# A change to a kernel

A Trainium2 kernel in Tile for eight cores. Each change is traced through the code before it is run; then its result is given, and at the end why.

## The inputs

From the reference program:

~~~python
D_MODEL = 1024
BATCH = 1
SEQ = 1024
DEPTH = 1
SSD_D_INNER = 1024
SSD_HEAD_DIM = 64
SSD_HEADS = SSD_D_INNER // SSD_HEAD_DIM
SSD_GROUPS = 2
SSD_D_STATE = 128
SSD_CONV = 4
SSD_CHUNK = 128
SSD_CONV_DIM = SSD_D_INNER + 2 * SSD_GROUPS * SSD_D_STATE
SSD_NORM_EPS = 1e-5
DA_HEADS = 8
DA_HEAD_DIM = 64
DA_WIDTH = DA_HEADS * 2 * DA_HEAD_DIM
ROPE_THETA = 500000.0
ROPE_DIM = DA_HEAD_DIM // 4
Q_BLOCK = 128
SUBLN_EPS = 1e-5
D_FF = 2816
FFN_CONV = 3
N_BRANCH = 2
NORM_EPS = 1e-6
IN_SPLITS = (
    SSD_D_INNER,
    SSD_D_INNER + SSD_CONV_DIM,
    SSD_D_INNER + SSD_CONV_DIM + SSD_HEADS,
    SSD_D_INNER + SSD_CONV_DIM + SSD_HEADS + DA_WIDTH,
    SSD_D_INNER + SSD_CONV_DIM + SSD_HEADS + 2 * DA_WIDTH,
    SSD_D_INNER + SSD_CONV_DIM + SSD_HEADS + 3 * DA_WIDTH,
)
IN_WIDTH = SSD_D_INNER + SSD_CONV_DIM + SSD_HEADS + 3 * DA_WIDTH + N_BRANCH * D_MODEL
kernel_name = 'hybrid_ssd_diffattn_gated_convffn'
~~~

The reference program's inputs, by name, type and shape, before any split over the cores:

~~~text
x: bfloat16 [1, 1024, 1024]
c: bfloat16 [1, 1024]
w_ada: bfloat16 [1, 1024, 6144]
b_ada: bfloat16 [1, 6144]
pre_norm1_w: bfloat16 [1, 1024]
w_in: bfloat16 [1, 1024, 7696]
conv_ssd_w: bfloat16 [1, 4, 1536]
conv_ssd_b: bfloat16 [1, 1536]
dt_bias: bfloat16 [1, 16]
a_log: bfloat16 [1, 16]
d_skip: bfloat16 [1, 16]
ssd_norm_w: bfloat16 [1, 1024]
w_ssd_o: bfloat16 [1, 1024, 1024]
lambda_q1: bfloat16 [1, 64]
lambda_k1: bfloat16 [1, 64]
lambda_q2: bfloat16 [1, 64]
lambda_k2: bfloat16 [1, 64]
subln_w: bfloat16 [1, 128]
w_attn_o: bfloat16 [1, 1024, 1024]
w_out: bfloat16 [1, 1024, 1024]
post_norm1_w: bfloat16 [1, 1024]
pre_norm2_w: bfloat16 [1, 1024]
w_up: bfloat16 [1, 1024, 5632]
conv_ffn_w: bfloat16 [1, 3, 5632]
conv_ffn_b: bfloat16 [1, 5632]
w_down: bfloat16 [1, 2816, 1024]
post_norm2_w: bfloat16 [1, 1024]
~~~

## The kernel

This version passes the check below. Parts that the changes do not touch are left out, as marked.

~~~python
import numpy as np
import ml_dtypes
import concourse.bass as bass
import concourse.tile as tile
from concourse import mybir
AF = mybir.ActivationFunctionType
ALU = mybir.AluOpType
BF = mybir.dt.bfloat16
F32 = mybir.dt.float32
AX = mybir.AxisListType.X
ALL = [list(range(8))]
NEG = -1.0e30
def input_shard_spec():
    return {}
def _const_bf():
    p = np.arange(128)
    ident = np.eye(128)
    u = (p[:, None] <= p[None, :]).astype(np.float32)
    sl = (p[:, None] > p[None, :]).astype(np.float32)
    mq = np.where(p[None, :] > p[:, None], NEG, 0.0)
    mk = np.where(p[:, None] > p[None, :], NEG, 0.0)
    ones = np.ones((128, 128))
    return np.concatenate([ident, u, sl, mq, mk, ones], axis=1).astype(ml_dtypes.bfloat16)
def _const_q():
    p = np.zeros((128, 128))
    for s in range(2):
        for j in range(8):
            p[64 * s + 8 + j, 64 * s + j] = -1.0
# ... lines 29 to 33 left out
    for s in range(2):
        for j in range(2):
            co[64 * s + 8 * j:64 * s + 8 * j + 8] = np.cos(ang)
            si[64 * s + 8 * j:64 * s + 8 * j + 8] = np.sin(ang)
    return np.concatenate([p, co, si], axis=1).astype(ml_dtypes.bfloat16)
def kernel(tc, ins, outs):
    nc = tc.nc
    V, S, G, T, Y = nc.vector, nc.scalar, nc.gpsimd, nc.tensor, nc.sync
    out = outs[0]
    pid = nc.partition_id()
    def dep(inst, on):
        tc.add_manual_dep(
            inst.ins, on.ins.name,
            mybir.DependencyInfo(mybir.DependencyClass.Sync, mybir.DependencyReason.DATA),
            reason="stream")
    chain = []
    def stream(out_ap, in_ap, depth=3):
        i = Y.dma_start(out=out_ap, in_=in_ap)
        if len(chain) >= depth:
            dep(i, chain[-depth])
        chain.append(i)
        return i
    with tc.sbuf_pool(name="c", bufs=1) as cp, tc.sbuf_pool(name="w", bufs=1) as wp, \
            tc.sbuf_pool(name="t", bufs=2) as tp, tc.psum_pool(name="ps", bufs=3) as pp:
        def ps(shape, dt=F32, name="ps"):
            return pp.tile(shape, dt, tag="ps", name=name, bufs=3)
        def ps2(name="S"):
            return pp.tile([128, 1024], F32, tag="S", name=name, bufs=2)
        TAGS = {"qb": ("pT", 4), "qr": ("pT", 4), "b512": ("pT", 4), "jk5": ("jk", 2)}
        def tt(shape, dt, name, bufs=2):
            tag, bufs = TAGS.get(name, (name, bufs))
            return tp.tile(shape, dt, tag=tag, name=name, bufs=bufs)
        R2 = 54 * 1024
        PR = R2
        P2 = PR + 32 * 1024
        HR = P2 + 40 * 1024
        def at(shape, dt, name, off):
            return wp.tile(shape, dt, name=name, offset=off)
# ... lines 72 to 80 left out
        wao = at([128, 8, 1024], BF, "wao", PR + 16384)
        wout = at([128, 8, 1024], BF, "wout", 0)
        slots = [16384 + 4096 * i for i in range(9)] + [P2 + 4096 * i for i in range(10)] + [PR + 4096 * i for i in range(8)]
        slots += [4096 * i for i in range(4)] + [16384, 20480]
        wup = [at([128, 8, 256], BF, f"wup{i}", slots[i]) for i in range(22)]
        wdn = [at([128, 2, 1024], BF, f"wdn{i}", slots[22 + i]) for i in range(11)]
        og = at([128, 8, 1024], BF, "og", 24576)
        hTo = at([128, 8, 131], BF, "hTo", 43072)
        dgx = [at([128, 128], BF, f"dg{i}", 45184 + 256 * i) for i in range(7)] + [cp.tile([128, 128], BF, name="dg7")]
# ... lines 90 to 113 left out
        hT = at([128, 8, 1027], BF, "hT", HR)
        x1 = at([128, 1024], F32, "x1", HR)
        yn = at([128, 8, 128], BF, "yn", HR + 4096)
        ms_ = at([128, 8, 128], BF, "ms_", HR + 6144)
        mT = at([128, 8, 128], BF, "mT", HR + 8192)
        x1b = at([128, 8, 128], BF, "x1b", HR + 10240)
        tb = at([128, 1024], BF, "tb", HR + 4096)
        hT2 = at([128, 8, 130], BF, "hT2", HR + 12288)
        x2 = at([128, 1024], BF, "x2", HR + 14368)
        w_ada = ins["w_ada"][0]
        w_in = ins["w_in"][0]
        w_up = ins["w_up"][0]
        xd_ = ins["x"][0]
        def kp(ap):
            return ap.rearrange("(k p) n -> p k n", p=128)
        def r128(v):
            return v.rearrange("(k p) -> k p", p=128)
        t1 = cp.tile([106, 128], BF, name="t1")
        S.dma_start(out=t1[0:8, :], in_=r128(ins["c"][0]))
        xo = cp.tile([128, 1024], BF, name="xo")
        stream(xo[:], xd_[bass.ds(pid * 128, 128), :])
        cb = cp.tile([128, 768], BF, name="cb")
        S.dma_start(out=cb[:], in_=nc.inline_tensor(_const_bf(), name="cbf")[:, :])
        IDN, U, SL, MQ, MK, ONE = [cb[:, 128 * i:128 * i + 128] for i in range(6)]
        S.dma_start(out=t1[16:24, :], in_=r128(ins["pre_norm2_w"][0]))
        S.dma_start(out=t1[8:16, :], in_=r128(ins["pre_norm1_w"][0]))
        S.dma_start(out=t1[24:72, :], in_=r128(ins["b_ada"][0]))
        stream(ada1[:], kp(w_ada[:, bass.ds(pid * 256, 256)]))
        for i in range(8):
            stream(xt[i][:], xd_[128 * i:128 * i + 128, :], 4)
        for j, o in enumerate((2576, 3600)):
            stream(wqkv[:, :, 128 * j:128 * j + 128], kp(w_in[:, bass.ds(pid * 128 + o, 128)]))
        pq_ = cp.tile([128, 128], BF, name="pq_")
        cqd = nc.inline_tensor(_const_q(), name="cqd")
        Y.dma_start(out=pq_[:], in_=cqd[:, 0:128])
        stream(cq[:], cqd[:, 128:2176])
        stream(wqkv[:, :, 256:384], kp(w_in[:, bass.ds(pid * 128 + 4624, 128)]))
        stream(wqkv[:, :, 384:386], kp(w_in[:, bass.ds(pid * 2 + 2560, 2)]))
        stream(wbc[:], kp(w_in[:, 2048:2560]))
        stream(wxs[:], kp(w_in[:, bass.ds(pid * 128 + 1024, 128)]))
        stream(ada2[:], kp(w_ada[:, bass.ds(pid * 512 + 2048, 512)]))
        stream(wz[:], kp(w_in[:, bass.ds(pid * 128, 128)]))
        for j, o in enumerate((5648, 6672)):
            stream(wg[:, :, 128 * j:128 * j + 128], kp(w_in[:, bass.ds(pid * 128 + o, 128)]))
        def ld(w, n, depth=2):
            for q in range(4):
                stream(w[:, 2 * q:2 * q + 2, :], kp(ins[n][0][256 * q:256 * q + 256, :]), depth)
        def ld_up(i, depth=2):
            o = 256 * (i // 2) + 2816 * (i % 2)
            stream(wup[i][:], kp(w_up[:, o:o + 256]), depth)
        def ld_dn(i):
            stream(wdn[i][:], kp(ins["w_down"][0][256 * i:256 * i + 256, :]))
        ld(wso, "w_ssd_o")
        ld(wao, "w_attn_o")
        nhalf = cp.tile([128, 8], F32, name="nhalf")
        V.memset(nhalf[:], -0.5)
        def rsqrt(dst, src, scale, eps, name):
            n = src.shape[-1]
            tmp = tt([128, n], F32, "rs" + name)
            V.tensor_scalar(tmp[:], src, scale, eps, ALU.mult, ALU.add)
            G.tensor_tensor(dst, tmp[:], nhalf[:, 0:n], ALU.pow)
        pc = ps([128, 8], BF)
        T.transpose(pc[:], t1[0:8, :], IDN[0:8, 0:8])
        ct = cp.tile([128, 8], F32, name="ct")
        V.tensor_copy(ct[:], pc[:])
        cth = cp.tile([128, 8], F32, name="cth")
        S.activation(cth[:], ct[:], AF.Tanh, scale=0.5)
        csl = cp.tile([128, 8], BF, name="csl")
        V.scalar_tensor_tensor(csl[:], cth[:], 1.0, ct[:], ALU.add, ALU.mult)
        def modvec(wt, nb, name, extra=None):
            nt = nb + (extra is not None)
            ms = cp.tile([128, nt], F32, name="ms" + name)
            if extra is not None:
                extra(ms[:, nb:nt])
            pm = ps([128, nb])
            for j in range(nb):
                for k in range(8):
                    T.matmul(pm[:, j:j + 1], lhsT=wt[:, k, 128 * j:128 * j + 128], rhs=csl[:, k:k + 1], start=k == 0, stop=k == 7)
            V.tensor_scalar(ms[:, 0:nb], pm[:], 0.5, None, ALU.mult)
            mg = cp.tile([128, 8, nt], F32, name="mg" + name)
            with tc.collective(replica_groups=ALL, shared_outs=[mg[:]], sems=1) as cc:
                inc = cc.remote_dma_broadcast_einops(mg[:], ms[:], remote_sem=cc.sems[0], repeat="R p f -> S p R f")
                cc.wait_inc(cc.sems[0], inc, acquire=[mg[:]])
            return mg
        def own_scale(dst):
            ssx = cp.tile([128, 1], F32, name="ssx")
            jk = tt([128, 1024], BF, "jk")
            S.activation(jk[:], xo[:], AF.Square, accum_out=ssx[:])
            rsqrt(dst, ssx[:], 1.0 / 1024, 1e-6, "x")
        m1 = modvec(ada1, 2, "1", own_scale)
        pt0 = ps([128, 72], BF)
        T.transpose(pt0[:], t1[0:72, :], IDN[0:72, 0:72])
        PT0 = cp.tile([128, 72], F32, name="PT0")
# ... lines 207 to 211 left out
        sh1 = cp.tile([128, 8], F32, name="sh1")
        A1 = cp.tile([128, 8], F32, name="A1")
# ... lines 214 to 220 left out
        for g in range(2):
            for k in range(8):
                if k % 4 == 0:
                    big = ps2()
                px = big[:, 512 * (k % 2):512 * (k % 2) + 512] if k % 4 < 2 else ps([128, 512])
                for i in range(4):
                    T.matmul(px[:, 128 * i:128 * i + 128], lhsT=xt[4 * g + i][:, 128 * k:128 * k + 128], rhs=dgx[4 * g + i][:], start=True, stop=True)
                dst = hT[:, k, 3 + 512 * g:3 + 512 * g + 512]
                if k % 2 == 0:
                    S.activation(dst, px[:, 0:512], AF.Identity, bias=sh1[:, k:k + 1], scale=A1[:, k:k + 1])
                else:
                    V.tensor_scalar(dst, px[:, 0:512], A1[:, k:k + 1], sh1[:, k:k + 1], ALU.mult, ALU.add)
        def rows(dst, src):
            dep(G.dma_start(out=dst, in_=src), first_dg)
        rows(t1[72:76, :], r128(ins["conv_ssd_b"][0, 1024:1536]))
        for j in range(4):
            rows(t1[76 + 4 * j:80 + 4 * j, :], r128(ins["conv_ssd_w"][0, j, 1024:1536]))
        rows(t1[92:93, :], ins["conv_ssd_b"][:, bass.ds(pid * 128, 128)])
        rows(t1[93:97, :], ins["conv_ssd_w"][0, :, bass.ds(pid * 128, 128)])
        rows(t1[97:105, :], r128(ins["ssd_norm_w"][0]))
        rows(t1[105:106, :], ins["subln_w"][:, :])
        lamv = cp.tile([128, 4, 64], BF, name="lamv")
        for j, n in enumerate(("lambda_q1", "lambda_k1", "lambda_q2", "lambda_k2")):
            rows(lamv[:, j, :], ins[n][0, :].partition_broadcast(128))
        dtv = cp.tile([128, 2, 2], BF, name="dtv")
        rows(dtv[:, 0, :], ins["dt_bias"][0, bass.ds(pid * 2, 2)].partition_broadcast(128))
        rows(dtv[:, 1, :], ins["a_log"][0, bass.ds(pid * 2, 2)].partition_broadcast(128))
        dsk = cp.tile([128, 1], BF, name="dsk")
        for h in range(2):
            rows(dsk[64 * h:64 * h + 64, :], ins["d_skip"][0, bass.ds(pid * 2 + h, 1)].partition_broadcast(64))
        pn_w = cp.tile([16, 128], BF, name="pn_w")
        rows(pn_w[0:8, :], r128(ins["post_norm1_w"][0]))
        rows(pn_w[8:16, :], r128(ins["post_norm2_w"][0]))
        t2 = cp.tile([88, 128], BF, name="t2")
        t3 = cp.tile([88, 128], BF, name="t3")
# ... lines 256 to 261 left out
        PT1 = cp.tile([128, 106], F32, name="PT1")
        V.tensor_copy(PT1[:], pt[:])
        hw = cp.tile([128, 25], F32, name="hw")
# ... lines 265 to 271 left out
        def qk_proj(j, g):
            p_ = ps2()
            for k in range(8):
                T.matmul(p_[:, 0:512], lhsT=wqkv[:, k, 128 * j:128 * j + 128], rhs=hT[:, k, 3 + 512 * g:515 + 512 * g], start=k == 0, stop=k == 7)
            qb = tt([128, 512], BF, "qb")
            S.activation(qb[:], p_[:, 0:512], AF.Copy, scale=0.125 if j == 0 else 1.0)
            return qb
        def qk_rot(j, g, qb):
            dst = (qT, kT)[j]
            sl_ = slice(512 * g, 512 * g + 512)
            p2_ = ps([128, 512])
            T.matmul(p2_[:], lhsT=pq_[:], rhs=qb[:], start=True, stop=True)
            qr = tt([128, 512], BF, "qr")
            V.tensor_tensor(qr[:], p2_[:], cq[:, 1024 + 512 * g:1536 + 512 * g], ALU.mult)
            V.tensor_tensor(dst[:, sl_], qb[:], cq[:, sl_], ALU.mult)
            V.tensor_tensor(dst[:, sl_], dst[:, sl_], qr[:], ALU.add)
        dtr = cp.tile([128, 8, 2], F32, name="dtr")
        def v_tiles(i0, n):
            p_ = ps([128, 3, 130])
            for i in range(n):
                for k in range(8):
                    t0 = 3 + 128 * (i0 + i)
                    T.matmul(p_[:, i, :], lhsT=hT[:, k, t0:t0 + 128], rhs=wqkv[:, k, 256:386], start=k == 0, stop=k == 7)
            S.copy(va[:, i0:i0 + n, :], p_[:, 0:n, 0:128])
            V.tensor_copy(dtr[:, i0:i0 + n, :], p_[:, 0:n, 128:130])
        V.memset(xr[:, 0:3], 0.0)
        def xs_half(g):
            px = ps([128, 512])
            for k in range(8):
                T.matmul(px[:], lhsT=wxs[:, k, :], rhs=hT[:, k, 3 + 512 * g:515 + 512 * g], start=k == 0, stop=k == 7)
            S.copy(xr[:, 3 + 512 * g:515 + 512 * g], px[:])
        def xs_conv(g):
            px = ps([128, 512])
            sl_ = slice(512 * g, 512 * g + 512)
            for tap in range(4):
                T.matmul(px[:], lhsT=cdg[:, 16 + tap, :], rhs=xr[:, tap + 512 * g:tap + 512 * g + 512], start=tap == 0, stop=tap == 3)
            S.activation(xth[:, sl_], px[:], AF.Tanh, bias=hw[:, 20:21])
            S.activation(xc[:, sl_], px[:], AF.Identity, bias=hw[:, 20:21])
            V.scalar_tensor_tensor(xsT[:, sl_], xth[:, sl_], 1.0, xc[:, sl_], ALU.add, ALU.mult)
        def a2a(dst, src, st=None):
            with tc.collective(replica_groups=ALL, shared_outs=[dst], sems=1, stream=st) as cc:
                inc = cc.remote_dma_broadcast_einops(dst, src, remote_sem=cc.sems[0], rearrange="R p S f -> S p R f")
                cc.wait_inc(cc.sems[0], inc, acquire=[dst])
        q0 = qk_proj(0, 0)
        k0 = qk_proj(1, 0)
# ... lines 317 to 323 left out
        bct = cp.tile([128, 4, 128], BF, name="bct")
        bcs = cp.tile([128, 4, 128], BF, name="bcs")
        def bc_proj(b2):
            pb = ps([128, 2, 131])
            for j in range(2):
                b = 2 * b2 + j
                for k in range(8):
                    T.matmul(pb[:, j, :], lhsT=wbc[:, k, 128 * b:128 * b + 128], rhs=hTo[:, k, :], start=k == 0, stop=k == 7)
            S.copy(bcr[:, 2 * b2:2 * b2 + 2, :], pb[:])
        def bc_conv():
            pb = ps([128, 4, 128])
            for b in range(4):
                for tap in range(4):
                    T.matmul(pb[:, b, :], lhsT=cdg[:, 4 * b + tap, :], rhs=bcr[:, b, tap:tap + 128], start=tap == 0, stop=tap == 3)
            for b in range(4):
                if b % 2 == 0:
                    S.activation(bcx[:, b, :], pb[:, b, :], AF.Identity, bias=hw[:, b:b + 1])
                else:
                    V.tensor_scalar(bcx[:, b, :], pb[:, b, :], hw[:, b:b + 1], None, ALU.add)
        def bc_send():
            S.activation(bct[:], bcx[:], AF.Tanh)
            V.scalar_tensor_tensor(bcs[:].rearrange("p a b -> p (a b)"), bct[:].rearrange("p a b -> p (a b)"), 1.0, bcx[:].rearrange("p a b -> p (a b)"), ALU.add, ALU.mult)
            for g in range(2):
                for j in range(2):
                    V.tensor_copy(bsend[:, 4 * g:4 * g + 4, j, :], bcs[:, g + 2 * j, :].unsqueeze(1).to_broadcast([128, 4, 128]))
        def bc_send2():
            pbt = ps([128, 2, 128], BF)
            for g in range(2):
                T.transpose(pbt[:, g, :], bcs[:, g, :], IDN)
            for g in range(2):
                S.copy(bsend[:, 4 * g:4 * g + 4, 2, :], pbt[:, g, :].unsqueeze(1).to_broadcast([128, 4, 128]))
            a2a(brecv[:].rearrange("p r a b -> p r (a b)"), bsend[:].rearrange("p r a b -> p r (a b)"))
        lj = cp.tile([128, 64], F32, name="lj")
        ls = cp.tile([128, 2], F32, name="ls")
        for j in range(2):
            V.scalar_tensor_tensor(lj[:], lamv[:, 2 * j, :], 1.0, lamv[:, 2 * j + 1, :], ALU.mult, ALU.mult, accum_out=ls[:, j:j + 1])
        le = cp.tile([128, 2], F32, name="le")
        S.activation(le[:], ls[:], AF.Exp)
        lamc = cp.tile([128, 2], F32, name="lamc")
        V.memset(lamc[:, 0:1], 1.0)
        V.scalar_tensor_tensor(lamc[:, 1:2], le[:, 1:2], -0.2, le[:, 0:1], ALU.add, ALU.subtract)
        av = cp.tile([128, 2], F32, name="av")
        S.activation(av[:], dtv[:, 1, :], AF.Exp)
        sub8 = cp.tile([128, 1], F32, name="sub8")
        V.tensor_scalar(sub8[:], PT1[:, 105:106], 0.8, None, ALU.mult)
        asend = cp.tile([128, 8, 128], BF, name="asend")
        att = {}
        def a1(i):
            cols = 128 * (i + 1)
            pS = [ps2(), ps2()]
            for lo in range(0, cols, 512):
                hi = min(cols, lo + 512)
                for s in range(2):
                    first = T.matmul(pS[s][:, lo:hi], lhsT=qT[64 * s:64 * s + 64, 128 * i:128 * i + 128], rhs=kT[64 * s:64 * s + 64, lo:hi], start=True, stop=hi != cols)
            for s in range(2):
                T.matmul(pS[s][:, cols - 128:cols], lhsT=IDN, rhs=MQ, start=False, stop=True)
            nm = tt([128, 2], F32, "nm")
            att["S", i] = (pS, nm)
            return first
        def a2max(i, s):
            pS, nm = att["S", i]
            V.reduce_max(nm[:, s:s + 1], pS[s][:, 0:128 * (i + 1)], axis=AX, negate=True)
        def a2exp(i):
            pS, nm = att["S", i]
            cols = 128 * (i + 1)
            sm = tt([128, 2], F32, "sm")
            pr = [tt([128, 1024], BF, "P", 4) for _ in range(2)]
            for s in range(2):
                S.activation(pr[s][:, 0:cols], pS[s][:, 0:cols], AF.Exp, bias=nm[:, s:s + 1], accum_out=sm[:, s:s + 1])
            att["P", i] = (pr, sm)
        def a3(i):
            pr, sm = att["P", i]
            rc = tt([128, 2], F32, "rc")
            V.reciprocal(rc[:], sm[:])
            V.tensor_tensor(rc[:], rc[:], lamc[:], ALU.mult)
            dg = tt([128, 2, 128], BF, "dga")
            for s in range(2):
                V.tensor_scalar(dg[:, s, :], IDN, rc[:, s:s + 1], None, ALU.mult)
            att["P", i] = (pr, dg)
        def c1(i):
            pr, dg = att["P", i]
            pbs = []
            for b0 in range(0, i + 1, 4):
                nb = min(4, i + 1 - b0)
                pt_ = ps([128, 4, 128])
                for j in range(b0, b0 + nb):
                    for s in range(2):
                        T.matmul(pt_[:, j - b0, :], lhsT=pr[s][:, 128 * j:128 * j + 128], rhs=dg[:, s, :], start=s == 0, stop=s == 1)
                pb_ = tt([128, 4, 128], BF, "pT", 4)
                S.copy(pb_[:, 0:nb, :], pt_[:, 0:nb, :])
                pbs.append((b0, nb, pb_))
            att["T", i] = pbs
        po = pp.tile([128, 4, 128], F32, tag="o", name="po", bufs=1)
        def c2(i):
            for b0, nb, pb_ in att["T", i]:
                for j in range(b0, b0 + nb):
                    T.matmul(po[:, i % 2, :], lhsT=pb_[:, j - b0, :], rhs=va[:, j, :], start=j == 0, stop=j == i)
            oq = tt([128, 128], BF, "oq")
            so = tt([128, 1], F32, "so")
            S.activation(oq[:], po[:, i % 2, :], AF.Square, accum_out=so[:])
            att["O", i] = (po, so)
        def c3(i):
            po, so = att["O", i]
            ro = tt([128, 1], F32, "ro")
            rsqrt(ro[:], so[:], 1.0 / 128, 1e-5, "o")
            att["R", i] = ro
        def c4(i):
            obb = tt([128, 128], BF, "obb")
            S.activation(obb[:], att["O", i][0][:, i % 2, :], AF.Copy, scale=att["R", i][:])
            att["B", i] = obb
        def d1(i):
            pt2 = ps([128, 128], BF)
            tr = T.transpose(pt2[:], att["B", i][:], IDN)
            S.activation(asend[:, i, :], pt2[:], AF.Copy, scale=sub8[:])
            return tr
        dt = cp.tile([128, 8, 2], F32, name="dt")
        la = cp.tile([128, 8, 2], F32, name="la")
        de = cp.tile([128, 2, 8, 2], F32, name="de")
        pv = [cp.tile([128, 128], F32, name=f"pv{j}") for j in range(3)]
        dD = cp.tile([128, 128], BF, name="dD")
        dskf = cp.tile([128, 1], F32, name="dskf")
        yrecv = cp.tile([128, 8, 128], BF, name="yrecv")
        grecv = cp.tile([128, 8, 2, 128], BF, name="grecv")
        GB = cp.tile([128, 2, 1024], BF, name="GB")
        CF = cp.tile([128, 4, 44], F32, name="CF")
        A2 = cp.tile([128, 8], F32, name="A2")
        mod2 = cp.tile([128, 32], F32, name="mod2")
        sh2 = mod2[:, 8:16]
        def f_dt1():
            dtb = dtv[:, 0, :].unsqueeze(1).to_broadcast([128, 8, 2])
            V.tensor_tensor(dt[:], dtr[:], dtb, ALU.add)
            S.activation(dt[:], dt[:], AF.Softplus)
        lab = cp.tile([128, 8, 2], BF, name="lab")
        def f_dt2():
            V.scalar_tensor_tensor(la[:], dt[:], -1.0, av[:].unsqueeze(1).to_broadcast([128, 8, 2]), ALU.mult, ALU.mult)
            V.tensor_copy(lab[:], la[:])
            for g in range(2):
                G.tensor_tensor(laU[:, 4 * g:4 * g + 4], U.unsqueeze(1).unsqueeze(1).to_broadcast([128, 4, 2, 128]), lab[:, 4 * g:4 * g + 4].unsqueeze(3).to_broadcast([128, 4, 2, 128]), ALU.mult)
        def f_pd():
            pd = ps([128, 32])
            labf = lab[:].rearrange("p c h -> p (c h)")
            T.matmul(pd[:, 0:16], lhsT=SL, rhs=labf, start=True, stop=True)
            T.matmul(pd[:, 16:32], lhsT=ONE, rhs=labf, start=True, stop=True)
            S.activation(de[:].rearrange("p a c h -> p (a c h)"), pd[:], AF.Exp)
        def f_xs2():
            V.tensor_copy(dskf[:], dsk[:])
            V.tensor_scalar(dD[:], IDN, dskf[:], None, ALU.mult)
        def f_z(g):
            pz = ps([128, 512])
            for k in range(8):
                T.matmul(pz[:], lhsT=wz[:, k, :], rhs=hT[:, k, 3 + 512 * g:515 + 512 * g], start=k == 0, stop=k == 7)
            zt = tt([128, 512], F32, "f512", 3)
            S.activation(zt[:], pz[:], AF.Tanh, scale=0.5)
            V.scalar_tensor_tensor(sz[:, 512 * g:512 * g + 512], zt[:], 1.0, pz[:], ALU.add, ALU.mult)
        def f_ea():
            for g in range(2):
                pe = ps([128, 4, 128])
                for h in range(2):
                    T.matmul(pe[64 * h:64 * h + 64, :, :], lhsT=ONE[:, 0:64], rhs=laU[:, 4 * g:4 * g + 4, h, :], start=True, stop=True)
                S.activation(eaT[:, 512 * g:512 * g + 512].rearrange("p (c t) -> p c t", c=4), pe[:], AF.Exp)
        def f_dec(h):
            for g in range(2):
                pe = ps([128, 4, 128])
                T.matmul(pe[:], lhsT=SL, rhs=laU[:, 4 * g:4 * g + 4, h, :], start=True, stop=True)
                S.activation(dec[:, h, 4 * g:4 * g + 4, :], pe[:], AF.Exp)
        def f_xt():
            pxt = ps([128, 8, 128], BF)
            for c in range(8):
                T.transpose(pxt[:, c, :], xsT[:, 128 * c:128 * c + 128], IDN)
            V.tensor_tensor(xdt[:], pxt[:].rearrange("p c (h d) -> p (c h) d", h=2), dt[:].rearrange("p c h -> p (c h)").unsqueeze(2).to_broadcast([128, 16, 64]), ALU.mult)
            V.tensor_tensor(xde[:], xdt[:], de[:, 0].rearrange("p c h -> p (c h)").unsqueeze(2).to_broadcast([128, 16, 64]), ALU.mult)
        def f_cb():
            for g in range(2):
                pcb = ps([128, 4, 128])
                for c in range(4):
                    T.matmul(pcb[:, c, :], lhsT=brecv[:, 4 * g + c, 0, :], rhs=brecv[:, 4 * g + c, 1, :], start=True, stop=True)
                V.tensor_tensor(cbm[:, 4 * g:4 * g + 4, :], pcb[:], U.unsqueeze(1).to_broadcast([128, 4, 128]), ALU.mult)
        def f_wt():
            for h in range(2):
                V.tensor_tensor(dec[:, h], cbm[:], dec[:, h], ALU.mult)
        def f_state():
            V.memset(pvb[:, 0, :], 0.0)
            for g in range(2):
                pst = ps([128, 4, 128])
                for c in range(4):
                    cc_ = 4 * g + c
                    if cc_ == 7:
                        continue
                    T.matmul(pst[:, c, :], lhsT=brecv[:, cc_, 2, :], rhs=xde[:, 2 * cc_:2 * cc_ + 2, :].rearrange("p h d -> p (h d)"), start=True, stop=True)
                for c in range(4):
                    cc_ = 4 * g + c
                    if cc_ == 7:
                        continue
                    new, old = pv[(cc_ + 1) % 3], pv[cc_ % 3]
                    if cc_ == 0:
                        V.tensor_copy(new[:], pst[:, c, :])
                    else:
                        for h in range(2):
                            V.scalar_tensor_tensor(new[:, 64 * h:64 * h + 64], old[:, 64 * h:64 * h + 64], de[:, 1, cc_, h:h + 1], pst[:, c, 64 * h:64 * h + 64], ALU.mult, ALU.add)
                    G.tensor_copy(pvb[:, cc_ + 1, :], new[:])
        def f_y(g):
            p1 = ps([128, 512])
            p2 = ps([128, 512])
            T.matmul(p1[:], lhsT=dD[:], rhs=xsT[:, 512 * g:512 * g + 512], start=True, stop=False)
            for c in range(4):
                cc_ = 4 * g + c
                for h in range(2):
                    T.matmul(p1[64 * h:64 * h + 64, 128 * c:128 * c + 128], lhsT=xdt[:, 2 * cc_ + h, :], rhs=dec[:, h, cc_, :], start=False, stop=c == 3)
                T.matmul(p2[:, 128 * c:128 * c + 128], lhsT=pvb[:, cc_, :], rhs=brecv[:, cc_, 1, :], start=True, stop=True)
            ya = tt([128, 512], F32, "f512", 3)
            V.tensor_tensor(ya[:], p2[:], eaT[:, 512 * g:512 * g + 512], ALU.mult)
            V.tensor_tensor(ya[:], ya[:], p1[:], ALU.add)
            V.scalar_tensor_tensor(ysend[:, 4 * g:4 * g + 4, :].rearrange("p a b -> p (a b)"), ya[:], 0.5, sz[:, 512 * g:512 * g + 512], ALU.mult, ALU.mult)
            if g == 1:
                a2a(yrecv[:], ysend[:], "y")
        def f_gate(a, g):
            pg = ps([128, 512])
            for k in range(8):
                T.matmul(pg[:], lhsT=wg[:, k, 128 * a:128 * a + 128], rhs=hT[:, k, 3 + 512 * g:515 + 512 * g], start=k == 0, stop=k == 7)
            S.activation(gsend[:, 4 * g:4 * g + 4, a, :], pg[:].rearrange("p (r t) -> p r t", r=4), AF.Tanh, scale=0.5)
            if a == 1 and g == 1:
                a2a(grecv[:].rearrange("p r a t -> p r (a t)"), gsend[:].rearrange("p r a t -> p r (a t)"), "g")
        def f_gb():
            m2 = att["m2"][:].rearrange("p r j -> p (r j)")
            V.tensor_tensor(mod2[:], m2, PT1[:, 40:72], ALU.add)
            V.scalar_tensor_tensor(A2[:], mod2[:, 16:24], 1.0, PT1[:, 16:24], ALU.add, ALU.mult)
            ppn = ps([128, 16], BF)
            T.transpose(ppn[:], pn_w[:], IDN[0:16, 0:16])
            g12 = cp.tile([128, 16], BF, name="g12")
            V.scalar_tensor_tensor(g12[:, 0:8], mod2[:, 0:8], 32.0, ppn[:, 0:8], ALU.mult, ALU.mult)
            V.scalar_tensor_tensor(g12[:, 8:16], mod2[:, 24:32], 32.0, ppn[:, 8:16], ALU.mult, ALU.mult)
            pgr = ps([16, 128], BF)
            T.transpose(pgr[:], g12[:], IDN)
            gr = cp.tile([16, 128], BF, name="gr")
            V.tensor_copy(gr[:], pgr[:])
            for a in range(2):
                for hf in range(2):
                    pgb = ps([128, 512])
                    for c in range(4):
                        j = 8 * a + 4 * hf + c
                        T.matmul(pgb[:, 128 * c:128 * c + 128], lhsT=IDN[0:16, j:j + 1].to_broadcast([16, 128]), rhs=gr[:], start=True, stop=True)
                    S.copy(GB[:, a, 512 * hf:512 * hf + 512], pgb[:])
            for j, t_ in enumerate((t2, t3)):
                pcf = ps([128, 88], BF)
                T.transpose(pcf[:], t_[:], IDN[0:88, 0:88])
                V.tensor_copy(CF[:, 2 * j:2 * j + 2, :].rearrange("p a b -> p (a b)"), pcf[:])
        def scale_wso():
            for r in range(8):
                i = V.tensor_scalar(wso[:, r, :], wso[:, r, :], PT1[:, 97 + r:98 + r], None, ALU.mult)
                nosync(i, firsts[-1])
        def f_yn():
            y2 = tt([128, 8, 128], BF, "jk")
            V.tensor_tensor(y2[:], yrecv[:], yrecv[:], ALU.mult)
            pss = ps([128, 2])
            for g in range(2):
                for r in range(4):
                    T.matmul(pss[:, g:g + 1], lhsT=y2[:, 4 * g + r, :], rhs=ONE[:, 0:1], start=r == 0, stop=r == 3)
            yrs = tt([128, 2], F32, "yrs")
            rsqrt(yrs[:], pss[:], 1.0 / 512, 1e-5, "y")
            dgy = tt([128, 2, 128], BF, "dga")
            py = ps([128, 2, 128])
            for g in range(2):
                V.tensor_scalar(dgy[:, g, :], IDN, yrs[:, g:g + 1], None, ALU.mult)
                T.matmul(py[:, g, :], lhsT=ONE, rhs=dgy[:, g, :], start=True, stop=True)
            pyb = tt([128, 2, 128], BF, "dga")
            S.copy(pyb[:], py[:])
            for g in range(2):
                gp = att["gp", g] = (x1b if g else yn)
                V.tensor_tensor(gp[:], grecv[:, :, 0, :], pyb[:, g, :].unsqueeze(1).to_broadcast([128, 8, 128]), ALU.mult)
        def f_so(hf):
            pz = att["pz", hf] = ps2()
            for g in range(2):
                for c in range(4):
                    for r in range(4 * g, 4 * g + 4):
                        last = T.matmul(pz[:, 512 * g + 128 * c:512 * g + 128 * c + 128], lhsT=wso[:, r, 512 * hf + 128 * c:512 * hf + 128 * c + 128], rhs=yrecv[:, r, :], start=r == 4 * g, stop=r == 4 * g + 3)
            return last
        def f_ms(hf):
            pz = att["pz", hf]
            hs_ = slice(4 * hf, 4 * hf + 4)
            ab = [tt([128, 4, 128], BF, "b512") for _ in range(2)]
            for g in range(2):
                V.tensor_tensor(ab[g][:], pz[:, 512 * g:512 * g + 512].rearrange("p (a b) -> p a b", a=4), att["gp", g][:, hs_, :], ALU.mult)
            V.tensor_tensor(ms_[:, hs_, :], ab[0][:], ab[1][:], ALU.add)
        def f_mod2():
            att["m2"] = modvec(ada2, 4, "2")
            ld(wout, "w_out")
            for i in range(4):
                ld_up(i)
        order = list(range(7, -1, -1))
        hto = lambda: V.tensor_copy(hTo[:], hT[:, :, bass.ds(pid * 128, 131)])
        def f_early(lo, hi):
            for i in range(lo, hi):
                ld_up(i, 2 if i < 9 else 1)
        f1 = [[lambda: v_tiles(3, 3), lambda: v_tiles(6, 2), hto],
              [lambda: bc_proj(0), lambda: bc_proj(1), f_dt1],
              [bc_conv, f_dt2, lambda: xs_conv(0)],
              [lambda: xs_conv(1), f_xs2, f_pd, f_ea, lambda: f_dec(0)],
              [lambda: f_dec(1), f_xt, f_cb],
              [f_state, f_wt, f_gb],
              [lambda: f_y(0)],
              []]
        f2 = [[lambda: xs_half(0)],
              [lambda: xs_half(1), f_mod2],
              [bc_send, lambda: f_z(0), bc_send2],
              [lambda: f_z(1), lambda: f_gate(0, 0)],
              [lambda: f_gate(0, 1), lambda: f_gate(1, 0), lambda: f_gate(1, 1), lambda: f_early(4, 9)],
              [scale_wso],
              [lambda: f_y(1)],
              []]
        def nosync(inst, on):
            tc.add_manual_dep(
                inst.ins, on.ins.name,
                mybir.DependencyInfo(mybir.DependencyClass.NoSync, mybir.DependencyReason.DATA),
                reason="order")
        def warm(n, after):
            for _ in range(n):
                nosync(T.matmul(po[:, 2:4, :], lhsT=IDN, rhs=cb[:, 0:256], start=True, stop=True), after)
        gwarm = cp.tile([128, 1], F32, name="gwarm")
        firsts = []
        for t_ in range(9):
            cur = order[t_] if t_ < 8 else None
            p1_ = order[t_ - 1] if t_ >= 1 else None
            p2_ = order[t_ - 2] if t_ >= 2 else None
            if cur is not None:
                firsts.append(a1(cur))
                a2max(cur, 0)
                a2max(cur, 1)
# ... lines 651 to 654 left out
            if cur is not None:
                for f in f1[t_]:
                    f()
            if p1_ is not None:
                c2(p1_)
            if cur is not None:
                for f in f2[t_]:
                    f()
            if p1_ is not None:
                c3(p1_)
            if cur is not None:
                a3(cur)
                c1(cur)
        c4(order[7])
        lastd = d1(order[7])
        warm(8, lastd)
        S.activation(gwarm[:], asend[:, 0, 0:1], AF.Gelu_apprx_tanh)
        sxx = cp.tile([128, 1], F32, name="sxx")
        jks = tt([128, 1024], BF, "jk")
        S.activation(jks[:], xo[:], AF.Square, accum_out=sxx[:])
        arecv = cp.tile([128, 8, 128], BF, name="arecv")
        a2a(arecv[:], asend[:], "a")
        V.tensor_scalar(grecv[:], grecv[:], 0.5, 0.5, ALU.mult, ALU.add)
        f_yn()
        f_so(0)
        f_so(1)
        f_ms(0)
        f_ms(1)
        pm = ps2()
        first = None
        p_as = []
        for hf in range(2):
            p_a = ps([128, 4, 128])
            for c in range(4):
                for r in range(8):
                    i = T.matmul(p_a[:, c, :], lhsT=wao[:, r, 512 * hf + 128 * c:512 * hf + 128 * c + 128], rhs=arecv[:, r, :], start=r == 0, stop=r == 7)
                    first = first or i
            mb = tt([128, 4, 128], BF, "b512")
            gsl = slice(4 * hf, 4 * hf + 4)
            V.tensor_tensor(mb[:], p_a[:], grecv[:, gsl, 1, :], ALU.mult)
            V.tensor_tensor(mT[:, gsl, :], mb[:], ms_[:, gsl, :], ALU.add)
        for r, h2 in [(r, h2) for r in range(4) for h2 in range(2)] + [(r, h2) for h2 in range(2) for r in range(4, 8)]:
            last = T.matmul(pm[:, 512 * h2:512 * h2 + 512], lhsT=mT[:, r, :], rhs=wout[:, r, 512 * h2:512 * h2 + 512], start=r == 0, stop=r == 7)
        warm(22, last)
        for j in range(11):
            for i in (2 * j, 2 * j + 1):
                if i >= 9:
                    ld_up(i, 3)
                    if i == 9:
                        dep(chain[-1], first)
            if j < 9:
                ld_dn(j)
        st = tt([128, 2], F32, "stm")
        stt_ = tt([128, 2], F32, "stt")
        stx = tt([128, 2], F32, "stx")
        H = [slice(0, 512), slice(512, 1024)]
        for hf in range(2):
            jk = tt([128, 512], BF, "jk5")
            S.activation(jk[:], pm[:, H[hf]], AF.Square, accum_out=st[:, hf:hf + 1])
            V.tensor_tensor(tb[:, H[hf]], pm[:, H[hf]], GB[:, 0, H[hf]], ALU.mult)
            if hf == 1:
                smm = tt([128, 1], F32, "smm")
                V.tensor_scalar(smm[:], st[:, 0:1], st[:, 1:2], 1024e-6, ALU.add, ALU.add)
                rm = tt([128, 1], F32, "rm")
                G.tensor_tensor(rm[:], smm[:], nhalf[:, 0:1], ALU.pow)
            jx = tt([128, 512], BF, "jx")
            V.scalar_tensor_tensor(jx[:], tb[:, H[hf]], 2.0, xo[:, H[hf]], ALU.mult, ALU.mult, accum_out=stx[:, hf:hf + 1])
            jk = tt([128, 512], BF, "jk5")
            S.activation(jk[:], tb[:, H[hf]], AF.Square, accum_out=stt_[:, hf:hf + 1])
        rm32 = tt([128, 1], F32, "rm32")
        V.tensor_scalar(rm32[:], rm[:], 32.0, None, ALU.mult)
        sv = tt([128, 4], F32, "sv")
        V.tensor_tensor(sv[:, 0:1], stx[:, 0:1], stx[:, 1:2], ALU.add)
        V.tensor_tensor(sv[:, 1:2], stt_[:, 0:1], stt_[:, 1:2], ALU.add)
        V.scalar_tensor_tensor(sv[:, 2:3], sv[:, 1:2], rm[:], sv[:, 0:1], ALU.mult, ALU.add)
        V.scalar_tensor_tensor(sv[:, 3:4], sv[:, 2:3], rm[:], sxx[:], ALU.mult, ALU.add)
        sm2 = tt([128, 1], F32, "smh")
        V.tensor_scalar(sm2[:], sv[:, 3:4], 0.0, 1024e-6, ALU.max, ALU.add)
        r2 = tt([128, 1], F32, "rh")
        G.tensor_tensor(r2[:], sm2[:], nhalf[:, 0:1], ALU.pow)
        dg2 = cp.tile([128, 2, 128], BF, name="dg2")
        V.tensor_scalar(dg2[:, 0, :], IDN, r2[:], 32.0, ALU.mult, ALU.mult)
        V.tensor_scalar(dg2[:, 1, :], IDN, r2[:], rm32[:], ALU.mult, ALU.mult)
        for hf in range(2):
            ph = ps([128, 4, 128])
            for c in range(4):
                k = 4 * hf + c
                T.matmul(ph[:, c, :], lhsT=xo[:, 128 * k:128 * k + 128], rhs=dg2[:, 0, :], start=True, stop=False)
                T.matmul(ph[:, c, :], lhsT=tb[:, 128 * k:128 * k + 128], rhs=dg2[:, 1, :], start=False, stop=True)
            for c in range(4):
                k = 4 * hf + c
                if hf == 0:
                    S.activation(hT2[:, k, 2:130], ph[:, c, :], AF.Identity, bias=sh2[:, k:k + 1], scale=A2[:, k:k + 1])
                else:
                    hT2i = V.tensor_scalar(hT2[:, k, 2:130], ph[:, c, :], A2[:, k:k + 1], sh2[:, k:k + 1], ALU.mult, ALU.add)
        for hf in range(2):
            sl_ = slice(512 * hf, 512 * hf + 512)
            nosync(V.scalar_tensor_tensor(x1[:, sl_], tb[:, sl_], rm[:], xo[:, sl_], ALU.mult, ALU.add), hT2i)
        hs = cp.tile([128, 8, 2], BF, name="hs")
        V.tensor_copy(hs[:], hT2[:, :, 128:130])
        hal = cp.tile([128, 9, 16], BF, name="hal")
        V.memset(hal[:, 0, :], 0.0)
        hsf = hs[:].rearrange("p k t -> p (k t)")
        with tc.collective(replica_groups=ALL, shared_outs=[hal[:, 1:9, :]], sems=1) as cc:
            inc = cc.remote_dma_broadcast_einops(hal[:, 1:9, :], hsf, remote_sem=cc.sems[0], repeat="R p f -> S p R f")
            cc.wait_inc(cc.sems[0], inc, acquire=[hal[:, 1:9, :]])
        px = ps2()
        pdn = ps2()
        pus = {}
        def up(b):
            pu = pus[b] = ps([128, 2, 130]) if b < 3 else px[:, 512 * (b - 3):512 * (b - 3) + 260].rearrange("p (a t) -> p a t", a=2)
            for a in range(2):
                wt = wup[2 * (b // 2) + a]
                for k in range(8):
                    T.matmul(pu[:, a, 2:130], lhsT=wt[:, k, 128 * (b % 2):128 * (b % 2) + 128], rhs=hT2[:, k, 2:130], start=k == 0, stop=k == 7)
        def up_halo(b):
            pu = pus[b]
            for a in range(2):
                wt = wup[2 * (b // 2) + a]
                for k in range(8):
                    T.matmul(pu[:, a, 0:2], lhsT=wt[:, k, 128 * (b % 2):128 * (b % 2) + 128], rhs=hT2[:, k, 0:2], start=k == 0, stop=k == 7)
        def up_all(b):
            pu = pus[b] = ps([128, 2, 130])
            for a in range(2):
                wt = wup[2 * (b // 2) + a]
                for k in range(8):
                    T.matmul(pu[:, a, :], lhsT=wt[:, k, 128 * (b % 2):128 * (b % 2) + 128], rhs=hT2[:, k, :], start=k == 0, stop=k == 7)
        def conv(b):
            pu = pus[b]
            cv = tt([128, 2, 128], F32, "cv", 3)
            for a in range(2):
                n = 22 * a + b
                S.activation(cv[:, a, :], pu[:, a, 2:130], AF.Identity, bias=CF[:, 3, n:n + 1], scale=CF[:, 2, n:n + 1])
                V.scalar_tensor_tensor(cv[:, a, :], pu[:, a, 1:129], CF[:, 1, n:n + 1], cv[:, a, :], ALU.mult, ALU.add)
                V.scalar_tensor_tensor(cv[:, a, :], pu[:, a, 0:128], CF[:, 0, n:n + 1], cv[:, a, :], ALU.mult, ALU.add)
            ge = tt([128, 128], F32, "ge", 3)
            S.activation(ge[:], cv[:, 0, :], AF.Gelu_apprx_tanh)
            G.tensor_tensor(fT[:, b, :], ge[:], cv[:, 1, :], ALU.mult)
        def down(b):
            for hf in range(2):
                T.matmul(pdn[:, 512 * hf:512 * hf + 512], lhsT=fT[:, b, :], rhs=wdn[b // 2][:, b % 2, 512 * hf:512 * hf + 512], start=b == 0, stop=b == 21)
        for b in range(5):
            up(b)
        V.tensor_copy(hT2[:, :, 0:2], hal[:, bass.ds(pid, 1), :].rearrange("p o (k t) -> p (o k) t", k=8))
        for b in range(5):
            up_halo(b)
            conv(b)
        ld_dn(9)
        ld_dn(10)
        for b in range(5, 22):
            up_all(b)
            conv(b)
            down(b - 5)
        for b in range(17, 22):
            down(b)
        st = tt([128, 2], F32, "stf")
        xas = []
        for hf in range(2):
            jk = tt([128, 512], BF, "jk5")
            S.activation(jk[:], pdn[:, H[hf]], AF.Square, accum_out=st[:, hf:hf + 1])
            xa = tt([128, 512], F32, "f512", 3)
            if hf:
                sm = tt([128, 1], F32, "smf")
                V.tensor_scalar(sm[:], st[:, 0:1], st[:, 1:2], 1024e-6, ALU.add, ALU.add)
                rf = tt([128, 1], F32, "rf")
                G.tensor_tensor(rf[:], sm[:], nhalf[:, 0:1], ALU.pow)
            V.tensor_tensor(xa[:], pdn[:, H[hf]], GB[:, 1, H[hf]], ALU.mult)
            xas.append(xa)
        for hf in range(2):
            sl_ = slice(512 * hf, 512 * hf + 512)
            V.scalar_tensor_tensor(x2[:, sl_], xas[hf][:], rf[:], x1[:, sl_], ALU.mult, ALU.add)
        with tc.collective(replica_groups=ALL, shared_outs=[og[:]], sems=1) as cc:
            inc = cc.remote_dma_broadcast_einops(og[:], x2[:], remote_sem=cc.sems[0], repeat="R p f -> S p R f")
            cc.wait_inc(cc.sems[0], inc, acquire=[og[:]])
        Y.dma_start(out=out[0].rearrange("(r p) f -> p r f", p=128), in_=og[:])
~~~

## The check

Each version is built for the chip and then run in the instruction-level simulator with its race detector on. The run must end, and the outputs must be finite and agree with the reference within bounds. A version can fail by a data race, a semaphore race, a deadlock, NaN or inf, wrong values, a read of memory that it has not written, or a refusal by the build. The simulator fills memory that was never written with NaN and refuses most reads of bytes that still belong to an earlier tile. Tile gives a tile its slot at its first write; tiles of one tag take their slots in the order in which the code first writes them, while other ready work may be reordered; a deadlock over slots is found when the kernel is built.

## Change 1, to the kernel above

~~~diff
--- before.py
+++ after.py
@@ -2,6 +2,8 @@
 import ml_dtypes
 import concourse.bass as bass
 import concourse.tile as tile
+from concourse.libnrt import PhysicalAddress, logical_to_physical_core_id
+from concourse.kernels.custom_comms.operand import get_peer_info
 from concourse import mybir
 AF = mybir.ActivationFunctionType
 ALU = mybir.AluOpType
@@ -10,6 +12,13 @@
 AX = mybir.AxisListType.X
 ALL = [list(range(8))]
 NEG = -1.0e30
+def core_address(arm, rank):
+    logical = arm.logical - arm.logical % 8 + rank
+    return PhysicalAddress.from_phys(logical_to_physical_core_id(logical, arm.node_id_4), node_id=arm.node_id_4)
+def route(arm):
+    return get_peer_info(arm.pa, core_address(arm, 0))
+def arrivals(arm):
+    return sum(bin(get_peer_info(core_address(arm, r), arm.pa).peer_dma_mask).count("1") for r in range(1, 8))
 def input_shard_spec():
     return {}
 def _const_bf():
@@ -566,14 +575,14 @@
             for j, t_ in enumerate((t2, t3)):
                 pcf = ps([128, 88], BF)
                 T.transpose(pcf[:], t_[:], IDN[0:88, 0:88])
-                V.tensor_copy(CF[:, 2 * j:2 * j + 2, :].rearrange("p a b -> p (a b)"), pcf[:])
+                att["cf"] = V.tensor_copy(CF[:, 2 * j:2 * j + 2, :].rearrange("p a b -> p (a b)"), pcf[:])
         def scale_wso():
             for r in range(8):
                 i = V.tensor_scalar(wso[:, r, :], wso[:, r, :], PT1[:, 97 + r:98 + r], None, ALU.mult)
-                nosync(i, firsts[-1])
+                nosync(i, att["cf"])
         def f_yn():
             y2 = tt([128, 8, 128], BF, "jk")
-            V.tensor_tensor(y2[:], yrecv[:], yrecv[:], ALU.mult)
+            att["y2"] = V.tensor_tensor(y2[:], yrecv[:], yrecv[:], ALU.mult)
             pss = ps([128, 2])
             for g in range(2):
                 for r in range(4):
@@ -619,16 +628,16 @@
               [bc_conv, f_dt2, lambda: xs_conv(0)],
               [lambda: xs_conv(1), f_xs2, f_pd, f_ea, lambda: f_dec(0)],
               [lambda: f_dec(1), f_xt, f_cb],
-              [f_state, f_wt, f_gb],
               [lambda: f_y(0)],
+              [scale_wso],
               []]
         f2 = [[lambda: xs_half(0)],
               [lambda: xs_half(1), f_mod2],
               [bc_send, lambda: f_z(0), bc_send2],
               [lambda: f_z(1), lambda: f_gate(0, 0)],
-              [lambda: f_gate(0, 1), lambda: f_gate(1, 0), lambda: f_gate(1, 1), lambda: f_early(4, 9)],
-              [scale_wso],
-              [lambda: f_y(1)],
+              [lambda: f_gate(0, 1), f_state, f_wt, lambda: f_gate(1, 0), lambda: f_gate(1, 1), lambda: f_early(4, 9)],
+              [lambda: f_y(1), f_gb],
+              [],
               []]
         def nosync(inst, on):
             tc.add_manual_dep(
@@ -667,7 +676,6 @@
                 c1(cur)
         c4(order[7])
         lastd = d1(order[7])
-        warm(8, lastd)
         S.activation(gwarm[:], asend[:, 0, 0:1], AF.Gelu_apprx_tanh)
         sxx = cp.tile([128, 1], F32, name="sxx")
         jks = tt([128, 1024], BF, "jk")
@@ -680,7 +688,6 @@
         f_so(1)
         f_ms(0)
         f_ms(1)
-        pm = ps2()
         first = None
         p_as = []
         for hf in range(2):
@@ -693,15 +700,16 @@
             gsl = slice(4 * hf, 4 * hf + 4)
             V.tensor_tensor(mb[:], p_a[:], grecv[:, gsl, 1, :], ALU.mult)
             V.tensor_tensor(mT[:, gsl, :], mb[:], ms_[:, gsl, :], ALU.add)
+        pm = [ps([128, 512]), ps([128, 512])]
         for r, h2 in [(r, h2) for r in range(4) for h2 in range(2)] + [(r, h2) for h2 in range(2) for r in range(4, 8)]:
-            last = T.matmul(pm[:, 512 * h2:512 * h2 + 512], lhsT=mT[:, r, :], rhs=wout[:, r, 512 * h2:512 * h2 + 512], start=r == 0, stop=r == 7)
-        warm(22, last)
+            last = T.matmul(pm[h2][:], lhsT=mT[:, r, :], rhs=wout[:, r, 512 * h2:512 * h2 + 512], start=r == 0, stop=r == 7)
+        warm(40, last)
         for j in range(11):
             for i in (2 * j, 2 * j + 1):
                 if i >= 9:
-                    ld_up(i, 3)
+                    ld_up(i, 2 if i < 13 else 4)
                     if i == 9:
-                        dep(chain[-1], first)
+                        dep(chain[-1], att["y2"])
             if j < 9:
                 ld_dn(j)
         st = tt([128, 2], F32, "stm")
@@ -710,13 +718,15 @@
         H = [slice(0, 512), slice(512, 1024)]
         for hf in range(2):
             jk = tt([128, 512], BF, "jk5")
-            S.activation(jk[:], pm[:, H[hf]], AF.Square, accum_out=st[:, hf:hf + 1])
-            V.tensor_tensor(tb[:, H[hf]], pm[:, H[hf]], GB[:, 0, H[hf]], ALU.mult)
+            S.activation(jk[:], pm[hf][:], AF.Square, accum_out=st[:, hf:hf + 1])
             if hf == 1:
                 smm = tt([128, 1], F32, "smm")
-                V.tensor_scalar(smm[:], st[:, 0:1], st[:, 1:2], 1024e-6, ALU.add, ALU.add)
+                smi = V.tensor_scalar(smm[:], st[:, 0:1], st[:, 1:2], 1024e-6, ALU.add, ALU.add)
                 rm = tt([128, 1], F32, "rm")
                 G.tensor_tensor(rm[:], smm[:], nhalf[:, 0:1], ALU.pow)
+            tbi = V.tensor_tensor(tb[:, H[hf]], pm[hf][:], GB[:, 0, H[hf]], ALU.mult)
+            if hf == 1:
+                nosync(tbi, smi)
             jx = tt([128, 512], BF, "jx")
             V.scalar_tensor_tensor(jx[:], tb[:, H[hf]], 2.0, xo[:, H[hf]], ALU.mult, ALU.mult, accum_out=stx[:, hf:hf + 1])
             jk = tt([128, 512], BF, "jk5")
@@ -747,11 +757,11 @@
                     S.activation(hT2[:, k, 2:130], ph[:, c, :], AF.Identity, bias=sh2[:, k:k + 1], scale=A2[:, k:k + 1])
                 else:
                     hT2i = V.tensor_scalar(hT2[:, k, 2:130], ph[:, c, :], A2[:, k:k + 1], sh2[:, k:k + 1], ALU.mult, ALU.add)
+        hs = cp.tile([128, 8, 2], BF, name="hs")
+        hsi = V.tensor_copy(hs[:], hT2[:, :, 128:130])
         for hf in range(2):
             sl_ = slice(512 * hf, 512 * hf + 512)
-            nosync(V.scalar_tensor_tensor(x1[:, sl_], tb[:, sl_], rm[:], xo[:, sl_], ALU.mult, ALU.add), hT2i)
-        hs = cp.tile([128, 8, 2], BF, name="hs")
-        V.tensor_copy(hs[:], hT2[:, :, 128:130])
+            nosync(V.scalar_tensor_tensor(x1[:, sl_], tb[:, sl_], rm[:], xo[:, sl_], ALU.mult, ALU.add), hsi)
         hal = cp.tile([128, 9, 16], BF, name="hal")
         V.memset(hal[:, 0, :], 0.0)
         hsf = hs[:].rearrange("p k t -> p (k t)")
@@ -793,10 +803,14 @@
         def down(b):
             for hf in range(2):
                 T.matmul(pdn[:, 512 * hf:512 * hf + 512], lhsT=fT[:, b, :], rhs=wdn[b // 2][:, b % 2, 512 * hf:512 * hf + 512], start=b == 0, stop=b == 21)
-        for b in range(5):
+        for b in range(4):
             up(b)
         V.tensor_copy(hT2[:, :, 0:2], hal[:, bass.ds(pid, 1), :].rearrange("p o (k t) -> p (o k) t", k=8))
-        for b in range(5):
+        for b in range(3):
+            up_halo(b)
+            conv(b)
+        up(4)
+        for b in range(3, 5):
             up_halo(b)
             conv(b)
         ld_dn(9)
@@ -805,6 +819,8 @@
             up_all(b)
             conv(b)
             down(b - 5)
+            if 12 <= b < 19:
+                G.memset(og[:, b - 11, :], 0.0)
         for b in range(17, 22):
             down(b)
         st = tt([128, 2], F32, "stf")
@@ -823,7 +839,18 @@
         for hf in range(2):
             sl_ = slice(512 * hf, 512 * hf + 512)
             V.scalar_tensor_tensor(x2[:, sl_], xas[hf][:], rf[:], x1[:, sl_], ALU.mult, ALU.add)
-        with tc.collective(replica_groups=ALL, shared_outs=[og[:]], sems=1) as cc:
-            inc = cc.remote_dma_broadcast_einops(og[:], x2[:], remote_sem=cc.sems[0], repeat="R p f -> S p R f")
-            cc.wait_inc(cc.sems[0], inc, acquire=[og[:]])
-        Y.dma_start(out=out[0].rearrange("(r p) f -> p r f", p=128), in_=og[:])
+        with tc.collective(replica_groups=ALL, shared_outs=[og[:]], sems=2) as cc:
+            for arm in tc.SwitchCoreId([mybir.EngineType.Pool]):
+                r = arm.logical % 8
+                if r == 0:
+                    cc.wait_entry_barrier(synchronizes=[og[:]])
+                    for j in range(2):
+                        cc.wait_inc(cc.sems[j], arrivals(arm), acquire=[og[:, :, H[j]]])
+                    continue
+                to = route(arm)
+                for j in range(2):
+                    cc.remote_dma(og[:, r, H[j]], x2[:, H[j]], remote_sem=cc.sems[j], pid=to.peer_pid, routing_id=to.peer_routing_id, dma_engine_mask=to.peer_dma_mask)
+        Y.dma_start(out=out[0][0:128, :], in_=x2[:])
+        o_ = out[0].rearrange("(r p) f -> p r f", p=128)
+        for j in range(2):
+            (S if j else Y).dma_start(out=o_[:, 1:8, H[j]], in_=og[:, 1:8, H[j]])
~~~

### Trace

1. The diff in order.
 - Imports and `core_address`, `route`, `arrivals`: host-side address helpers used at the end.
 - `att["cf"]`, `att["y2"]`: handles to two V instructions; `scale_wso` is tied to `att["cf"]`.
 - `f1`/`f2`: `f_state`, `f_wt` go to trip 4, `f_y(0)`, `f_y(1)`, `f_gb` to trip 5, `scale_wso` to trip 6.
 - `warm(8, lastd)` goes; `warm(22)` becomes `warm(40)` on `po[:, 2:4, :]`.
 - `pm` moves from tag S to two tiles of tag ps, with its readers.
 - Weight loads: depths 2 and 4, and a dep on `y2`.
 - `tbi` is placed behind `smi`, and the `x1` writes behind `hsi`.
 - `up(4)` moves behind three halo steps.
 - G memsets of `og` slots 1 to 7.
 - The last broadcast becomes a gather to rank 0 with two semaphores, and three output DMAs.

2. Does every scheduled function still run once, with handles set in time? `f1` has entries for trips 0 to 7: trip 5 holds `f_y(0)`, trip 6 `scale_wso`, trip 7 is empty. `f2` also has eight. At trip 4, `f_xt` and `f_cb` in `f1` precede `f_state` and `f_wt` in `f2`. `f_wt` multiplies `dec[:, h]`, written by `f_dec(0)` at trip 3 and `f_dec(1)` at trip 4. `f_y(0)` at trip 5 finds `pvb`, `dec`, `xdt`, `sz` and `eaT` written. `f_y(1)` then sends "y", after "g" was sent at trip 4, so the order of the two exchanges is unchanged. `f_gb` at trip 5 uses `att["m2"]` from trip 1 and sets `att["cf"]`; `scale_wso` reads it at trip 6. All eight scalings follow that copy on V, the direction of the edge.

3. Can the move of `f_state` collide through offsets? `pvb` is now first written before `f_gate(1, 0)`, which still reads `wg` and `hT`. The offsets of `pvb` and `wg` are in omitted lines, so an overlap cannot be read here. `hT` starts at HR, printed. This point stays open, with no printed line showing a fault.

4. Do the ps slots stall? The new order is `p_a` 0, `p_a` 1, `pm[0]`, `pm[1]`, `ph` 0, `ph` 1, then `up(0)` to `up(2)`, with three one-bank slots. `pm[0]` can take the third slot; `pm[1]` takes one that an `mb` multiply on V has freed. Those multiplies precede the pm matmuls, which need `mT` anyway. `ph` 0 takes the other `p_a` slot. `ph` 1 waits for a pm slot, released after the Square and `tbi`, neither of which needs `ph`. Each 512-column F32 pm fills exactly one 2 KiB bank. Tag S now runs pz 0, pz 1, `px`, `pdn`: `px` and `pdn` wait only for the `f_ms` reads. Total banks stay 3 + 4 + 1 = 8. No cycle appears.

5. Do the two accumulations into `pm` disturb each other? The r loop alternates h2 for r = 0 to 3, then finishes h2 = 0 and h2 = 1. The Trainium skill's PSUM page says `first_mm` clears bits over a whole bank in the quadrants written; `pm[0]` and `pm[1]` lie in separate banks, so both sums survive. `warm(40, last)` writes only columns 2 and 3 of `po`, whose real reader `c4(order[7])` came earlier; those columns are never read.

6. Are the new ordering edges consistent? `smi` needs both `st` columns, which S makes from `pm`; `tbi` for hf = 1 follows it and S does not need that `tb` for `st`. The `jx` and second Square come after `tb`. `hsi` reads `hT2[:, :, 128:130]` after S and V wrote columns 2 to 129; both `x1` halves then follow it on V. No edge points backwards.

7. Weight loads: at j = 0 to 3 only `ld_dn` runs; j = 4 loads `wup9`, whose dep is on `y2`. `y2` needs `yrecv`, not a later load. The `chain[-depth]` entries exist. The slots that later weights take from `wso`, `wao` and `wout` have real readers earlier in the code, so the weaker manual dep carries no correctness by itself.

8. Does `up(4)` read or write the wrong bytes? `up(3)` uses columns 0 to 259 of `px`, `up(4)` columns 512 to 771: banks 0 and 1 of `px`. `up(4)` reads only `hT2` columns 2 to 129. The halo copy writes columns 0 and 1 first, then halos 0, 1, 2 run, then `up(4)`, then halos 3 and 4. `conv(3)` follows its halo. `down(0)` still comes at b = 5, using `fT[:, 0]`.

9. Do the memsets destroy weights? `og` is at 24576 to 40960. `wup2` to `wup5` lie exactly there; they serve b = 2 to 5. The first memset is at b = 12, index 1; a middle one at b = 15, index 4; the last at b = 18, index 7. `wdn9` and `wdn10` end at 24576, and `wdn5` to `wdn8` end at 16384. Could omitted `fT` overlap `og`, making G wait on itself? `fT[:, 0]` comes in the code before the last use of `wup4`, so a `fT` over those bytes would have to wait for those weights, which is unlikely to be intended; the offset of `fT` is in omitted lines, so an overlap cannot be ruled out here. The memset is an SBUF write on G, which is legal.

10. Are the gathered bytes complete? Rank r in 1 to 7 sends `x2[:, H[j]]`, [128, 512], into `og[:, r, H[j]]`; two halves cover a row of 1024. Rank 0 writes its own rows 0 to 127 directly from `x2`, so `og[:, 0]` is never read. The remaining DMAs read only `og[:, 1:8, H[j]]`. On rank 0 these are remote data; on ranks 1 to 7 they are memset zeros, all written, hence no NaN.

11. Can rank 0 read before a half has landed? `arrivals` sums, over r = 1 to 7, the bit count of each sender's `peer_dma_mask`, and each half has its own `cc.sems[j]`. If each engine in the mask posts one increment, the wait needs all seven senders, and no increment of the other half can fill it. The Trainium skill's DMA page says each participating engine's last descriptor posts a +1 behind its data, and warns against two DMAs sharing a semaphore; here the wait is for the full sum, so an intermediate fill cannot meet it. Whether a remote mask counts that way exactly is not stated.

12. Can a sender overwrite before rank 0's memset? Rank 0 has `wait_entry_barrier(synchronizes=[og[:]])`; senders have only `cc.remote_dma`. Their readiness depends on the collective's entry through `shared_outs=[og[:]]`, as the earlier broadcasts, which also print no explicit wait, take theirs. How the builder does it is not printed, so this stays a residual risk.

13. Are zeros on ranks 1 to 7 a wrong result? Their `out` holds their own `x2` in rows 0 to 127 and zeros elsewhere. If every core's copy were compared, values would differ. The check names outputs against one reference and does not say which core's copy; the full output exists on rank 0, and the memsets keep the others finite. This is the largest uncertainty.

14. Weighing: slots, banks, handles and reuse close. The riskiest new access is the remote write into `og` on rank 0, closed on the receiving side by `wait_inc(cc.sems[j], arrivals(arm), acquire=[og[:, :, H[j]]])`. Left open are the comparison of other cores' outputs (F), the senders' entry barrier (B) and omitted offsets. The forecast is a pass, with F the likeliest alternative.

Verdict before the run: it passes the check (chance of passing: 69 in 100).

### Result

The version passed the check.

## Why change 1 passed

A near version read memory that it had not written, or went out of bounds:

~~~text
concourse.bass_interp.WorkerFailure: Worker process crashed during simulation: 2 (exit code 1)
Worker 2 raised RuntimeError: Attempt to read data for sbuf tensor og_164 (id: 57) accessed memory that's potentially conflicting with
- wup2_133 (line 80, id: 26)
- wup3_134 (line 80, id: 27)
- wup4_135 (line 80, 
~~~

From that version to this one:

~~~diff
--- before.py
+++ after.py
@@ -820,4 +820,6 @@
             conv(b)
             down(b - 5)
+            if 12 <= b < 19:
+                G.memset(og[:, b - 11, :], 0.0)
         for b in range(17, 22):
             down(b)
~~~

The easiest place to break is the final output on the seven ranks that gather nothing. `og` is [128, 8, 1024] BF at 24576, so 24576 to 40960, exactly the slots of `wup2` to `wup5`. On ranks 1 to 7 nothing is sent into `og`; those ranks only call `cc.remote_dma` out of `x2`. Yet the code after the join runs on every core and issues `in_=og[:, 1:8, H[j]]`. The rule, from the check's text, is that most reads of bytes still belonging to an earlier tile are refused.

The lines that keep it right are `if 12 <= b < 19:` and `G.memset(og[:, b - 11, :], 0.0)`: indices 1 to 7, all that the output DMAs read from `og`. `wup2` to `wup5` are last used at b = 5, before the first memset at b = 12.

The near version differs only by these two lines. Its message names worker 2, a read of `og_164`, and `wup2_133`, `wup3_134` and `wup4_135`. The two output DMAs of `og[:, 1:8, H[j]]` are the only reads of `og` in the printed code, so one of them found weight bytes on a core that gathers nothing. On rank 0 the arrivals supply the data, and the reads wait through `acquire=[og[:, :, H[j]]]`. The simulator pass settles nothing about the chip.

The trace in hindsight. The forecast was right. Step 10 decided it: on ranks 1 to 7 the output DMAs read "memset zeros, all written"; it feared only NaN, while the near version's message is a refusal over the `wup` bytes. Step 14 instead ranked the remote write on rank 0 as riskiest.

One slip, step 1: "`f_gb` to trip 5" is no move of trip; `f_gb` was already in trip 5, and only went from `f1` to `f2`. The other counts hold: `og` at 24576 to 40960, memset indices 1, 4 and 7, 8 banks.

The result settles step 13: zeros in rows 128 onward of the other ranks' copies do not fail this check. Step 12 rested on a guess about sender entry, and no race was reported. Steps 3 and 7 touched left-out offsets; no fault appeared.

To carry over. When a broadcast to all cores becomes a gather to one, check that the cores that receive nothing still write every byte of the buffer that shared code reads afterwards, above all where it reuses an earlier tile's offset.
